# A change to a kernel

A Trainium2 kernel in raw Bass. Each change is traced through the code before it is run; then its result is given, and at the end why.

## The inputs

From the reference program:

~~~python
D_MODEL = 1024
BATCH = 1
SEQ = 512
DEPTH = 2
DEC_BATCH = 8
DEC_SEQ = 8
PAST_LEN = 2048
PAGE_SIZE = 128
N_MIXERS = 2
N_ATTN_LAYERS = (DEPTH + 1) // 2
N_GLA_LAYERS = DEPTH // 2
EPS = 1e-6
WINDOW = 128
HEAD_DIM = 64
N_HEADS = D_MODEL // HEAD_DIM
N_KV_HEADS = 4
GROUP = N_HEADS // N_KV_HEADS
Q_DIM = N_HEADS * HEAD_DIM
KV_DIM = N_KV_HEADS * HEAD_DIM
GLA_HEADS = 4
GLA_DK = D_MODEL // 2
GLA_DV = D_MODEL
GLA_DK_HEAD = GLA_DK // GLA_HEADS
GLA_DV_HEAD = GLA_DV // GLA_HEADS
GLA_GATE_RANK = 16
GLA_GATE_NORMALIZER = 16.0
GLA_CHUNK = 64
GLA_IN_DIM = 2 * GLA_DK + 2 * GLA_DV + GLA_GATE_RANK
D_FF = -(-(8 * D_MODEL) // (3 * 256)) * 256
kernel_name = 'swa_gla_hybrid_decode_step'
_drawn_inputs = setup_inputs
def setup_inputs(seed: int = 0) -> dict:
    key = jax.random.key(seed)
    ks = jax.random.split(key, 18)
    f32 = jnp.float32
    nrm = lambda k, shape, scale: jax.random.normal(k, shape, f32) * scale
    return {
        'x_prompt': nrm(ks[0], (BATCH, SEQ, D_MODEL), 1.0),
        'x_sample': nrm(ks[1], (DEC_BATCH, DEC_SEQ, D_MODEL), 1.0),
        'cache_k': nrm(ks[2], (N_ATTN_LAYERS, DEC_BATCH, WINDOW, N_KV_HEADS, HEAD_DIM), 1.0),
        'cache_v': nrm(ks[3], (N_ATTN_LAYERS, DEC_BATCH, WINDOW, N_KV_HEADS, HEAD_DIM), 1.0),
        'state_gla': nrm(ks[4], (N_GLA_LAYERS, DEC_BATCH, GLA_HEADS, GLA_DK_HEAD, GLA_DV_HEAD), 1.0),
        'norm_mix': 1.0 + nrm(ks[5], (DEPTH, D_MODEL), 0.05),
        'norm_ffn': 1.0 + nrm(ks[6], (DEPTH, D_MODEL), 0.05),
        'norm_final': 1.0 + nrm(ks[7], (D_MODEL,), 0.05),
        'w_attn_in': nrm(ks[8], (N_ATTN_LAYERS, D_MODEL, Q_DIM + 2 * KV_DIM), D_MODEL ** -0.5),
        'w_attn_out': nrm(ks[9], (N_ATTN_LAYERS, Q_DIM, D_MODEL), Q_DIM ** -0.5),
        'attn_sinks': nrm(ks[10], (N_ATTN_LAYERS, N_HEADS), 0.5),
        'w_gla_in': nrm(ks[11], (N_GLA_LAYERS, D_MODEL, GLA_IN_DIM), D_MODEL ** -0.5),
        'w_gla_gate_up': nrm(ks[12], (N_GLA_LAYERS, GLA_GATE_RANK, GLA_DK), GLA_GATE_RANK ** -0.5),
        'b_gla_gate': nrm(ks[13], (N_GLA_LAYERS, GLA_DK), 0.1),
        'gla_out_norm': 1.0 + nrm(ks[14], (N_GLA_LAYERS, GLA_DV_HEAD), 0.05),
        'w_gla_out': nrm(ks[15], (N_GLA_LAYERS, GLA_DV, D_MODEL), GLA_DV ** -0.5),
        'w_ffn_in': nrm(ks[16], (DEPTH, D_MODEL, 2 * D_FF), D_MODEL ** -0.5),
        'w_ffn_out': nrm(ks[17], (DEPTH, D_FF, D_MODEL), D_FF ** -0.5),
    }
def setup_inputs(seed=0):
    import zlib
    import numpy as np
    out = dict(_drawn_inputs(seed))
    spreads = {}
    factors = {}
    for name, (base, spread) in spreads.items():
        noise = np.random.default_rng([zlib.crc32(name.encode()), seed]).standard_normal(out[name].shape)
        drawn = base * np.exp(spread * noise) if base else spread * noise
        out[name] = __import__('jax').numpy.asarray(drawn.astype(out[name].dtype))
    for name, factor in factors.items():
        out[name] = (out[name] * factor).astype(out[name].dtype)
    return out
~~~

## The kernel

This version passes the check below. Parts that the changes do not touch are left out, as marked.

~~~python
from contextlib import ExitStack
import numpy as np
import concourse.bass as bass
from concourse import mybir
F32 = mybir.dt.float32
FR = mybir.dt.float32r
BF16 = mybir.dt.bfloat16
U8 = mybir.dt.uint8
WIDTH = {F32: 4, FR: 4, BF16: 2, U8: 1}
ALU = mybir.AluOpType
ACT = mybir.ActivationFunctionType
P = 128
# ... lines 13 to 15 left out
NB, NT = 8, 8
NS_TOK = NB * NT
N = NP_TOK + NS_TOK
H = N // 2
NQB = NP_TOK // P
TT = NQB + 1
WIN = 128
HD = 64
NKV, GRP = 4, 4
CTX = WIN + NT
# ... lines 26 to 47 left out
        self.sem = sem
# ... lines 49 to 57 left out
class Chain:
    def __init__(self, eng, sem):
        self.eng, self.sem, self.n = eng, sem, 0
    def link(self, ins):
        self.n += 1
        ins.then_inc(self.sem, 1)
        self.eng.wait_ge(self.sem, self.n)
# ... lines 65 to 99 left out
def build(nc, io):
    with ExitStack() as es:
        def sem(name):
            return es.enter_context(nc.semaphore(name))
        arena = es.enter_context(nc.sbuf_tensor("arena", [P, 212800], U8))
        here = [16512]
        def at(name, off, shape, dt=F32):
# ... lines 107 to 123 left out
        ident = sb("ident", [P, P])
# ... lines 125 to 135 left out
        rd = sb("rd", [P, 2, 2])
        bm = sb("bm", [P, 4, NB])
# ... lines 138 to 140 left out
        km1 = sb("km1", [NS_TOK, NB])
# ... lines 142 to 153 left out
        QT = at("QT", r1, [P, 8, N])
        KT = at("KT", r1 + 18432, [P, 2, N])
        V = at("V", r1 + 23040, [P, TT, 256])
        OS = at("OS", r1 + 28160, [P, 2, 256])
        pn = at("pn", r1 + 30208, [P, 2, NB, NT])
        bias = at("bias", r2, [P, 16, 256])
        sbias = at("sbias", r2 + 16384, [P, 2, CTX])
        ktx = at("ktx", r2 + 17472, [P, 2, NB, CTX])
        PTs = at("PTs", r2 + 26176, [P, 2, 4, P])
        Vc = at("Vc", tail, [P, NB, 256])
        SC = at("SC", tail + 8192, [P, 2, 2, 260])
# ... lines 165 to 176 left out
        S = at("S", r2 + 11776, [P, NCH, DV])
        qm = at("qm", r2 + 19968, [P, NB, NB, NT])
        km = at("km", r2 + 22016, [NS_TOK, NB, P])
        og = at("og", r2 + 26112, [P, TT, DV])
        rz = at("rz", tail, [P, N])
        S0 = at("S0", tail + 2304, [P, NB, DV])
        cm = at("cm", tail + 10496, [P, 4 * P], U8)
        cms = at("cms", tail + 11008, [NS_TOK, NS_TOK], U8)
        eye8 = at("eye8", tail + 11072, [P, NB, NB])
        scanm = at("scanm", tail + 11328, [P, N], BF16)
        QS = sq
        gd = sq
        junk = acc
        ps = es.enter_context(nc.psum_tensor("ps", [P, 8, 512], F32))
        s_x = [sem(f"x_loaded{c}") for c in range(KC)]
        s_gain = sem("gains_loaded")
        s_const = sem("constants_loaded")
        s_attc = sem("attention_tables_loaded")
        s_glac = sem("gla_tables_loaded")
        s_out = sem("outputs_stored")
        arrived = [sem(f"weights_arrived{i}") for i in range(STAGE)]
        zeroed = sem("zero_written")
        hi_split = sem("weights_hi_split")
        act_split = sem("weights_hi_split_by_scalar")
        w_split = sem("weights_split")
        w_used = sem("blocks_done")
        x_new, sq_done, hi_done = sem("x_updated"), sem("squares_done"), sem("x_hi_done")
        acc_done, lo_done = sem("squares_added"), sem("x_lo_done")
        norm_mm, std_done, rbc_done = sem("norm_summed"), sem("rms_done"), sem("inv_rms_done")
        tile_read = Tally(sem("tile_read"), tiles_in_order())
        g_read, u_read = [sem("g_read0"), sem("g_read1")], [sem("u_read0"), sem("u_read1")]
        silu_done = [sem("silu_done0"), sem("silu_done1")]
        h_hi, h_lo = [sem("h_hi0"), sem("h_hi1")], [sem("h_lo0"), sem("h_lo1")]
        d_mul = [sem("down_scaled0"), sem("down_scaled1")]
# ... lines 211 to 219 stand in the diff
        gp = Tally(sem("gla_tensor"), gla_tensor_events())
        gv = Tally(sem("gla_vector"), gla_vector_events())
        ga = Tally(sem("gla_scalar"), gla_scalar_events())
        v_read = Tally(sem("v_tiles_read"), [(part, t) for part in range(3) for t in range(TT)])
        block = es.enter_context(nc.Block())
        def pair(b):
            return ps[:, b:b + 2, 0:H]
        def cols(t, c):
            return t[:, c, :].rearrange("p (a n) -> p a n", a=2)
        def halves(t):
            return t[:, :].rearrange("p (a n) -> p a n", a=2)
        @block.sync
        def _(sp):
            w = io["w_blocks"]
            sp.dma_start(wst[:, 0, :], w[0]).then_inc(arrived[0], 16)
            for n in range(1, STAGE):
                if n == 2:
                    for c in range(2, KC):
                        sp.dma_start(x[:, c, :], io["x"][:, c, :]).then_inc(s_x[c], 16)
                sp.dma_start(wst[:, n, :], w[n]).then_inc(arrived[n], 16)
                if n == 2:
                    consts = (("epsc", epsc), ("mean1", mean1), ("ident", ident), ("sinkp", sinkp), ("sinks", sinks),
                              ("bm", bm), ("bgate", bgate), ("gnorm", gnorm), ("wup", wup), ("km1", km1))
# ... lines 243 to 290 left out
        def _(pe):
            mm = nc.tensor.matmul
            def three(out, stat, mov, start, stop):
                mm(out, stat[0], mov[0], start=start, stop=False)
                mm(out, stat[0], mov[1], start=False, stop=False)
                return mm(out, stat[1], mov[0], start=False, stop=stop)
            def feature_block(b, slot, src, c0, nch, first, last, fresh=None, part=None):
                lo, hi = part or (0, nch)
                for c in range(lo, hi):
# ... lines 300 to 302 left out
                    for a in range(2):
                        s = slice(a * H, (a + 1) * H)
                        ins = three(ps[:, b + a, 0:H], (whi[:, slot, w], wlo[:, slot, w]),
                                    (src[0][:, c0 + c, s], src[1][:, c0 + c, s]),
# ... lines 307 to 314 left out
            def norm_sums(k, b, columns):
# ... lines 316 to 318 left out
                for a in range(2):
                    ins = mm(ps[:, b + a, 0:H], mean1[:, :], acc[:, a * H:(a + 1) * H], start=True, stop=True)
                if columns:
                    for t in range(TT):
                        m = min(P, N - t * P)
                        ins = mm(ps[0:m, 2, 2 * t:2 * t + 2], acc[:, t * P:t * P + m], mean1[:, 0:2],
# ... lines 325 to 334 left out
                            pe.wait_ge(lo_done, KC * fresh + k + 1)
                        if k == norm_before:
                            norm_sums(fresh, 0, True)
                        w = slice(c * width, (c + 1) * width)
                        for t in range(TT):
                            m = min(P, N - t * P)
                            tok = slice(t * P, t * P + m)
                            ins = three(ps[0:m, 3 + t, 0:width], (xhi[:, k, tok], xlo[:, k, tok]),
                                        (whi[:, n % RING, w], wlo[:, n % RING, w]), k == 0, k == KC - 1)
                    ins.then_inc(w_used, 1)
            v_blocks(B_V0, 2, 256, fresh=0, norm_before=KC - 1)
            pe.wait_ge(std_done, 1)
            tile(B_K, 0, xs)
            pe.wait_ge(v_read.sem, v_read[0, 0])
            tile(B_K + 1, 2, xs)
            tile(B_Q, 0, xs, before=("K", 0))
            pe.wait_ge(v_read.sem, v_read[0, TT - 1])
            pe.wait_ge(tile_read.sem, tile_read["K", 1])
            def scores(s):
                par = s % 2
                if s >= 2:
                    pe.wait_ge(sm_done, s - 1)
                if s < 32:
                    n, i = divmod(s, NQB)
                    pe.wait_ge(tile_read.sem, tile_read["Q", n])
                    k0 = (i - 1) * P if i else 0
# ... lines 361 to 367 stand in the diff
                    if s == 32:
                        pe.wait_ge(tile_read.sem, tile_read["Q", 7])
                        pe.wait_ge(s_ktx, 3)
                    q = slice(HD * e, HD * e + HD)
                    for b2 in range(2):
                        b = 2 * pb + b2
# ... lines 374 to 427 stand in the diff
                if n + 1 < 8:
                    blk = B_Q + n + 1
                    if i == 0:
                        pe.wait_ge(w_split, blk + 1)
                        pe.wait_ge(tile_read.sem, tile_read["Q", n])
                    ins = feature_block(0, blk % RING, xs, 0, KC, True, True, part=(2 * i, 2 * i + 2))
                    if i == NQB - 1:
                        ins.then_inc(w_used, 1)
                if s < 40:
                    scores(s)
                if 1 <= s < 41:
# ... lines 439 to 445 stand in the diff
                if m >= 2:
                    pe.wait_ge(x_new, m - 1)
                tile(B_O0 + m, 2 * (m % 2), hs)
            def ffn(l):
                k = 2 * l + 1
                pe.wait_ge(w_split, B_F1[l] + 1)
                pe.wait_ge(x_new, KC * k - 1)
                feature_block(0, B_F1[l] % RING, xs, 0, KC, True, True, fresh=k).then_inc(w_used, 1)
                norm_sums(k, 4, False)
                pe.wait_ge(w_split, B_F1[l] + 2)
                pe.wait_ge(x_new, KC * k)
                feature_block(2, (B_F1[l] + 1) % RING, xs, 0, KC, True, True).then_inc(w_used, 1)
                with pe.Fori(1, FC) as f:
                    for u in range(2):
                        pe.wait_ge(w_split, f * 2 + (B_F1[l] + u + 1))
                        pe.wait_ge([g_read, u_read][u][l], f)
                        feature_block(2 * u, (B_F1[l] + u) % RING, xs, 0, KC, True, True).then_inc(w_used, 1)
# ... lines 463 to 490 left out
            def gate_pre(h):
# ... lines 492 to 494 left out
                    pe.wait_ge(gv.sem, gv["on", h - 2] if h > 1 else gv["z", 0])
                for a in range(2):
                    ins = mm(ps[:, 4 + a, 0:H], wup[:, h, :], gd[0:RANK, a * H:(a + 1) * H], start=True, stop=True)
                ins.then_inc(gp.sem, gp.one("z", h))
            def scores_and_keys(h):
# ... lines 500 to 504 left out
                for t in range(NQB):
                    ts = slice(t * P, (t + 1) * P)
                    ins = mm(ps[:, 6, ts], k1[:, ts], q1[:, ts], start=True, stop=True)
                ins.then_inc(gp.sem, gp.one("at", h))
                mm(ps[0:NS_TOK, 7, 0:NS_TOK], k1[:, NP_TOK:N], q1[:, NP_TOK:N], start=True,
                   stop=True).then_inc(gp.sem, gp.one("ats", h))
                for t in range(NQB):
                    ts = slice(t * P, (t + 1) * P)
                    ins = mm(ps[:, 4, ts], k2[:, ts], ident[:, :], start=True, stop=True, is_transpose=True)
                ins.then_inc(gp.sem, gp.one("ke", h))
                mm(ps[0:NS_TOK, 5, 0:P], k2[:, NP_TOK:N], ident[:, :], start=True, stop=True,
                   is_transpose=True).then_inc(gp.sem, gp.one("kes", h))
            def state_updates(h):
                pe.wait_ge(ga.sem, ga["ke", h])
                pe.wait_ge(gv.sem, gv["ats", h])
                for u, (b, c) in enumerate(((6, 0), (7, 1), (4, 4), (5, 5))):
                    for i in range(2):
                        r = slice(CH * (c % 2), CH * (c % 2) + CH)
                        ins = mm(ps[:, b, i * DV:(i + 1) * DV], ke[r, (c + 2 * i) // 2, :],
                                 VG[r, (c + 2 * i) // 2, h * DV:(h + 1) * DV], start=True, stop=True)
                    ins.then_inc(gp.sem, gp.one(f"u{u}", h))
            def outputs(h):
                pe.wait_ge(gv.sem, gv["sb", h])
                for o in range(2):
                    for i in range(2):
                        t = 2 * o + i
                        out = slice(i * DV, (i + 1) * DV)
                        mm(ps[:, 6 + o, out], AT[:, t, :], VG[:, t, h * DV:(h + 1) * DV], start=True,
                           stop=False, skip_group_check=True)
                        for c in (2 * t, 2 * t + 1):
                            if c:
                                r = slice(CH * (c % 2), CH * (c % 2) + CH)
                                ins = mm(ps[r, 6 + o, out], q2[:, c * CH:(c + 1) * CH], S[:, c - 1, :],
# ... lines 538 to 541 left out
                mm(ps[0:NS_TOK, 4, 0:DV], AT[0:NS_TOK, NQB, 0:NS_TOK],
                   VG[0:NS_TOK, NQB, h * DV:(h + 1) * DV], start=True, stop=False)
                for b in range(NB):
                    ins = mm(ps[0:NS_TOK, 4, 0:DV], qm[:, b, :, :], S0[:, b, :], start=False,
                             stop=(b == NB - 1))
                ins.then_inc(gp.sem, gp.one("os", h))
            def sequence_updates(h):
                pe.wait_ge(gv.sem, gv["km", h])
                for i, b in enumerate((5, 6, 7, 4)):
                    if i == 1:
                        pe.wait_ge(ga.sem, ga["og", h])
                    for e in range(2):
                        ins = mm(ps[:, b, e * DV:(e + 1) * DV], km[:, 2 * i + e, :],
                                 VG[0:NS_TOK, NQB, h * DV:(h + 1) * DV], start=True, stop=True)
                    ins.then_inc(gp.sem, gp.one(f"v{i}", h))
            def turn_outputs(h):
                pe.wait_ge(gv.sem, gv["on", h])
                for d in range(2):
                    for t in range(NQB):
                        ins = mm(ps[:, 6 + d, t * P:(t + 1) * P], og[:, t, d * P:(d + 1) * P], ident[:, :],
                                 start=True, stop=True, is_transpose=True)
                    ins.then_inc(gp.sem, gp.one(f"y{d}", h))
                for d in range(2):
                    ins = mm(ps[:, 5, YS + d * NS_TOK:YS + (d + 1) * NS_TOK], og[0:NS_TOK, NQB, d * P:(d + 1) * P],
                             ident[0:NS_TOK, 0:NS_TOK], start=True, stop=True, is_transpose=True)
# ... lines 567 to 571 left out
            def project_out(m, c0, c1):
                if c0 == 0:
# ... lines 574 to 576 left out
                ins = feature_block(2 * m, (B_O1 + m) % RING, hs, 0, KC, True, True, part=(c0, c1))
# ... lines 578 to 612 left out
        def _(dve):
            chain = Chain(dve, v_chain)
            tt, ts, stt = nc.vector.tensor_tensor, nc.vector.tensor_scalar, nc.vector.scalar_tensor_tensor
# ... lines 616 to 621 left out
            def prepare(k, m, first=False):
                if k < 4:
                    dve.wait_ge(hi_done, m + (KC * k + 1))
                    stt(chunk(xlo, m), chunk(x, m), gain(k, m), raw(chunk(xhi, m)), ALU.mult,
# ... lines 626 to 631 left out
                else:
                    dve.wait_ge(acc_done, m + KC * k)
                    tt(acc[:, :], acc[:, :], sq[:, :], ALU.add).then_inc(acc_done, 1)
            def inv_rms(k, columns):
                dve.wait_ge(std_done, k + 1)
                ins = nc.vector.reciprocal(rbc[:, :], std[:, :])
                if columns:
                    nc.vector.reciprocal(rcol[:, 0:NQB], scol[:, 0:NQB])
                    ins = nc.vector.reciprocal(rcol[0:NS_TOK, NQB:TT], scol[0:NS_TOK, NQB:TT])
                ins.then_inc(rbc_done, 1)
                dve.wait_ge(rbc_done, k + 1)
            def read_values(part, last_block, dst, c0, width):
                dve.wait_ge(w_used, last_block + 1)
                for t in range(TT):
                    m = min(P, N - t * P)
                    ts(dst[0:m, t, c0:c0 + width], ps[0:m, 3 + t, 0:width], rcol[0:m, t:t + 1], None,
                       ALU.mult).then_inc(v_read.sem, v_read.one(part, t))
            def read_tile(key, n, b, dst, scale=None):
                dve.wait_ge(w_used, n + 1)
                ins = (tt(dst, pair(b), halves(rbc), ALU.mult) if scale is None else
                       stt(dst, pair(b), scale, halves(rbc), ALU.mult, ALU.mult))
                ins.then_inc(tile_read.sem, tile_read.one(*key))
            dve.wait_ge(arrived[0], 16)
            chain.link(nc.vector.tensor_copy(whi[:, 0, :], wst[:, 0, :]))
            tt(wlo[:, 0, :], wst[:, 0, :], raw(whi[:, 0, :]), ALU.subtract).then_inc(w_split, 1)
# ... lines 657 to 660 left out
            dve.wait_ge(s_const, 16 * N_CONST)
            inv_rms(0, True)
            read_values(0, B_V0 + 1, V, 0, 256)
            for t in range(2):
                read_tile(("K", t), B_K + t, 2 * t, cols(KT, t))
            dve.wait_ge(s_attc, 16 * N_ATTC)
            dve.wait_ge(tile_read.sem, tile_read["K", 1])
            nc.vector.tensor_copy(ktx[:, :, :, WIN:CTX],
                                  KT[:, :, NP_TOK:N].rearrange("p t (b k) -> p t b k", b=NB)).then_inc(s_ktx, 1)
            read_tile(("Q", 0), B_Q, 0, cols(QT, 0), HD ** -0.5)
            def biased(s):
                par = s % 2
                if s >= 2:
                    dve.wait_ge(pt_done, s - 1)
                if s < 32:
                    n, i = divmod(s, NQB)
                    c0 = 0 if i else P
                    nc.vector.tensor_copy(SC[:, par, :, 256:257], sinkp[:, n, :].unsqueeze(2))
# ... lines 679 to 685 stand in the diff
                else:
                    e = s % 2
# ... lines 688 to 710 stand in the diff
                src = ps[q, s % 2, t * P:(t + 1) * P].rearrange("p (b g j k) -> p g b j k", b=2, g=2, j=GRP)[:, t]
                tok = slice(NP_TOK + 2 * NT * pb, NP_TOK + 2 * NT * (pb + 1))
                return src, [o[q, GRP * t:GRP * (t + 1), tok].rearrange("p j (b k) -> p b j k", b=2)
                             for o in (hhi, hlo)]
            for s in range(43):
                n, i = divmod(s, NQB)
                if n + 1 < 8 and i == NQB - 1:
                    read_tile(("Q", n + 1), B_Q + n + 1, 0, cols(QT, n + 1), HD ** -0.5)
                    if (n + 1) % GRP == GRP - 1:
                        t = (n + 1) // GRP
                        dve.wait_ge(tile_read.sem, tile_read["Q", n + 1])
                        for b in range(NB):
                            tok = slice(NP_TOK + b * NT, NP_TOK + (b + 1) * NT)
                            c = 32 * (NB * t + b)
# ... lines 725 to 742 stand in the diff
                        src, (hi, lo) = sample_views(s - 3, t)
                        ins = tt(lo, src, raw(hi), ALU.subtract)
                    ins.then_inc(o_lo, 1)
            def add_projection(b0, k, m):
                dve.wait_ge(w_used, b0 + m + 1)
                tt(cols(x, m), pair(2 * (m % 2)), cols(x, m), ALU.add).then_inc(x_new, 1)
                prepare(k, m, m == 0)
            for m in range(KC):
                add_projection(B_O0, 1, m)
            def ffn(l):
                k = 2 * l + 1
                inv_rms(k, False)
                def hidden(f, first):
                    dve.wait_ge(w_used, f * 2 + (B_F1[l] + 1))
                    if not first:
                        dve.wait_ge(silu_done[l], f)
                    tt(halves(gs), pair(0), halves(rbc), ALU.mult).then_inc(g_read[l], 1)
                    dve.wait_ge(w_used, f * 2 + (B_F1[l] + 2))
                    dve.wait_ge(silu_done[l], f + 1)
                    tt(halves(h32), pair(2), halves(sg), ALU.mult).then_inc(u_read[l], 1)
                    dve.wait_ge(h_hi[l], f + 1)
                    tt(chunk(hlo, f), h32[:, :], raw(chunk(hhi, f)), ALU.subtract).then_inc(h_lo[l], 1)
# ... lines 765 to 767 left out
                def down(m, odd, first):
                    dve.wait_ge(w_used, m * 3 + (B_F2[l] + 3))
                    tt(halves(gs), pair(2 * odd), halves(rbc), ALU.mult).then_inc(d_mul[l], 1)
                    dve.wait_ge(d_mul[l], m + 1)
                    tt(chunk(x, m), gs[:, :], chunk(x, m), ALU.add).then_inc(x_new, 1)
# ... lines 773 to 779 left out
            chain.link(nc.vector.memset(AT[:, :, :], 0.0))
# ... lines 781 to 783 left out
            tt(gd[0:RANK, :].rearrange("p (a n) -> p a n", a=2), ps[0:RANK, 0:2, 0:H],
               rbc[0:RANK, :].rearrange("p (a n) -> p a n", a=2),
               ALU.mult).then_inc(tile_read.sem, tile_read.one("gate", 0))
# ... lines 787 to 789 left out
            nc.vector.tensor_copy(cms[:, :], k1[0:NS_TOK, 0:NS_TOK])
            chain.link(nc.vector.tensor_copy(scanm[:, :], q2[:, :]))
            def prompt_view(t):
                return t[:, 0:NP_TOK].rearrange("p (c k) -> p c k", k=CH)
            def sample_view(t):
                return t[:, NP_TOK:N].rearrange("p (c k) -> p c k", k=NT)
            def sig(ins, key, h):
                ins.then_inc(gv.sem, gv.one(key, h))
            def gates(h):
# ... lines 799 to 801 left out
                ts(halves(t1), pair(4), bgate[:, h:h + 1], None, ALU.add).then_inc(gv.sem, gv.one("z", h))
            def decay(h):
# ... lines 804 to 806 left out
                nc.vector.tensor_tensor_scan(bb[:, h % 2, :], scanm[:, :], t1[:, :], 0.0, ALU.mult,
                                             ALU.add).then_inc(gv.sem, gv.one("scan", h))
            def decayed(h):
                b = bb[:, h % 2, :]
                dve.wait_ge(gv.sem, gv["scan", h])
                for view, k in ((prompt_view, CH), (sample_view, NT)):
                    ins = tt(view(t1), view(b), view(b)[:, :, k // 2:k // 2 + 1].to_broadcast([P, 8, k]), ALU.subtract)
                ins.then_inc(gv.sem, gv.one("d1", h))
                for view, k in ((prompt_view, CH), (sample_view, NT)):
                    ins = tt(view(t2), view(b)[:, :, k - 1:k].to_broadcast([P, 8, k]), view(b), ALU.subtract)
# ... lines 817 to 819 left out
                tt(q1[:, :], q1[:, :], QK[:, 2 * h, :], ALU.mult).then_inc(gv.sem, gv.one("q1", h))
                dve.wait_ge(ga.sem, ga["e2", h])
                tt(k1[:, :], k1[:, :], QK[:, 2 * h + 1, :], ALU.mult).then_inc(gv.sem, gv.one("k1", h))
                dve.wait_ge(ga.sem, ga["ek", h])
                tt(k2[:, :], k2[:, :], QK[:, 2 * h + 1, :], ALU.mult).then_inc(gv.sem, gv.one("k2", h))
            def carried(h):
                dve.wait_ge(ga.sem, ga["e3", h])
                tt(q2[:, :], q2[:, :], QK[:, 2 * h, :], ALU.mult).then_inc(gv.sem, gv.one("q2", h))
# ... lines 828 to 843 left out
            def turned_outputs(h):
                dve.wait_ge(silr_done, 2 * h + 2)
                dve.wait_ge(gp.sem, gp["ys", h])
                for d, y in enumerate((t1, t2)):
                    stt(y[:, 0:NP_TOK], ps[:, 6 + d, :], gnorm[:, d:d + 1], silr[:, 2 * h + d, 0:NP_TOK],
                        ALU.mult, ALU.mult)
                    ins = stt(y[:, NP_TOK:N], ps[:, 5, YS + d * NS_TOK:YS + (d + 1) * NS_TOK], gnorm[:, d:d + 1],
                              silr[:, 2 * h + d, NP_TOK:N], ALU.mult, ALU.mult)
                sig(ins, "yt", h)
                dve.wait_ge(ga.sem, ga["hi", h])
                for d, y in enumerate((t1, t2)):
                    ins = tt(hlo[:, 2 * h + d, :], y[:, :], raw(hhi[:, 2 * h + d, :]), ALU.subtract)
                sig(ins, "lo", h)
            def masked_scores(h):
                if h:
                    dve.wait_ge(gp.sem, gp["os", h - 1])
                dve.wait_ge(gp.sem, gp["at", h])
# ... lines 861 to 863 left out
                sig(nc.vector.copy_predicated(AT[0:NS_TOK, NQB, 0:NS_TOK], cms[:, :],
                                              ps[0:NS_TOK, 7, 0:NS_TOK]), "ats", h)
            def by_sequence(h):
                dve.wait_ge(gv.sem, gv["q2", h])
                sig(tt(qm[:, :, :, :], sample_view(q2).unsqueeze(1).to_broadcast([P, NB, NB, NT]),
                       eye8[:, :, :].unsqueeze(3).to_broadcast([P, NB, NB, NT]), ALU.mult), "qm", h)
# ... lines 870 to 872 left out
                sig(tt(km[:, :, :], ke[0:NS_TOK, NQB, :].unsqueeze(1).to_broadcast([NS_TOK, NB, P]),
                       km1[:, :].unsqueeze(2).to_broadcast([NS_TOK, NB, P]), ALU.mult), "km", h)
            def states(h):
                if h:
                    dve.wait_ge(s_sp, 16 * h)
                for c in range(NCH):
# ... lines 879 to 884 left out
                    else:
                        ins = stt(S[:, c, :], S[:, c - 1, :], dcol[:, h % 2, c:c + 1], u, ALU.mult, ALU.add)
# ... lines 887 to 891 left out
                    else:
                        chain.link(ins)
            def sequence_states(h):
                dve.wait_ge(gp.sem, gp["v3", h])
                for b in range(NB):
                    ins = stt(S0[:, b, :], S0[:, b, :], dcol[:, h % 2, 8 + b:9 + b],
                              ps[:, (5, 6, 7, 4)[b // 2], (b % 2) * DV:(b % 2 + 1) * DV], ALU.mult, ALU.add)
                sig(ins, "v", h)
            def normed(h):
                dve.wait_ge(ga.sem, ga["rt", h])
                nc.vector.reciprocal(ss[:, 1, 0:NQB], ss[:, 1, 0:NQB])
                sig(nc.vector.reciprocal(ss[0:NS_TOK, 1, NQB:TT], ss[0:NS_TOK, 1, NQB:TT]), "rs", h)
                dve.wait_ge(gv.sem, gv["rs", h])
                for t in range(TT):
                    m = P if t < NQB else NS_TOK
                    ins = ts(og[0:m, t, :], og[0:m, t, :], ss[0:m, 1, t:t + 1], None, ALU.mult)
# ... lines 908 to 940 left out
            for m in range(KC):
                stt(x[:, m, :], x[:, m, :], gains[:, 4, m:m + 1], rbc[:, :], ALU.mult, ALU.mult).then_inc(y_done, 1)
        @block.scalar
        def _(act):
            chain = Chain(act, a_chain)
            fn = nc.scalar.activation
# ... lines 947 to 950 left out
            def prepare(k, m, first=False):
                if k:
                    act.wait_ge(x_new, m + (KC * (k - 1) + 1))
                if k < 4:
                    fn(chunk(xhi, m), chunk(x, m), ACT.Copy, scale=gain(k, m)).then_inc(hi_done, 1)
                if k or not first:
                    act.wait_ge(acc_done, m + KC * k)
                fn(sq[:, :] if isinstance(m, int) else sq[:, :].unsqueeze(1), chunk(x, m),
                   ACT.Square).then_inc(sq_done, 1)
            def rms(k, b, columns):
                act.wait_ge(norm_mm, k + 1)
                ins = fn(halves(std), pair(b), ACT.Sqrt, bias=epsc[:, :])
                if columns:
                    fn(scol[:, 0:NQB], ps[:, 2, 0:2 * NQB].rearrange("p (t e) -> p t e", e=2)[:, :, 0], ACT.Sqrt,
                       bias=epsc[:, :])
                    ins = fn(scol[0:NS_TOK, NQB:TT], ps[0:NS_TOK, 2, 2 * NQB:2 * NQB + 1], ACT.Sqrt,
                             bias=epsc[0:NS_TOK, :])
# ... lines 968 to 977 left out
            for dst, name in ((ktx[:, :, :, 0:WIN], "ktx"), (bias[:, :, :], "bias"), (sbias[:, :, :], "sbias"),
                              (Vc[:, :, :], "vc")):
                act.dma_start(dst, io[name]).then_inc(s_attc, 16)
            act.dma_start(io["k_kept"], io["k_cache"][:, NT:WIN, :]).then_inc(s_out, 16)
            act.dma_start(io["v_kept"], io["v_cache"][:, NT:WIN, :]).then_inc(s_out, 16)
            act.wait_ge(tile_read.sem, tile_read["K", 1])
            act.dma_start(io["k_new"], KT[:, :, NP_TOK - WIN:N]).then_inc(s_out, 16)
            act.dma_start(io["v_new"][0:P, :], V[:, NQB - 1, :]).then_inc(s_out, 16)
            act.dma_start(io["v_new"][P:P + NS_TOK, :], V[0:NS_TOK, NQB, :]).then_inc(s_out, 16)
            def exps(s):
                par = s % 2
                act.wait_ge(sm_done, s + 1)
                if s < 32:
                    c0 = 0 if s % NQB else P
                    for hd in range(2):
                        ins = fn(SC[:, par, hd, c0:257], SC[:, par, hd, c0:257], ACT.Exp, bias=nm[:, par, hd:hd + 1],
                                 accum_out=dn[:, par, hd:hd + 1])
                else:
                    ins = fn(SC[:, par, 0, 0:CTX + 1], SC[:, par, 0, 0:CTX + 1], ACT.Exp, bias=nm[:, par, 0:1],
                             accum_out=dn[:, par, 0:1])
                ins.then_inc(ex_done, 1)
            def turned(s):
                par = s % 2
                act.wait_ge(pt_done, s + 1)
# ... lines 1002 to 1025 stand in the diff
                        src = ps[q, e, t * P:(t + 1) * P].rearrange("p (b g j k) -> p g b j k", b=2, g=2, j=GRP)[:, t]
                        tok = slice(NP_TOK + 2 * NT * pb, NP_TOK + 2 * NT * (pb + 1))
                        ins = fn(hhi[q, GRP * t:GRP * (t + 1), tok].rearrange("p j (b k) -> p b j k", b=2), src,
                                 ACT.Copy)
                    ins.then_inc(o_hi, 1)
            for m in range(KC):
                prepare(1, m, m == 0)
            def ffn(l):
                k = 2 * l + 1
                rms(k, 4, False)
                def hidden(f, first):
                    act.wait_ge(g_read[l], f + 1)
                    if not first:
                        act.wait_ge(u_read[l], f)
                    fn(sg[:, :], gs[:, :], ACT.Silu).then_inc(silu_done[l], 1)
                    act.wait_ge(u_read[l], f + 1)
                    fn(chunk(hhi, f), h32[:, :] if isinstance(f, int) else h32[:, :].unsqueeze(1),
                       ACT.Copy).then_inc(h_hi[l], 1)
                n0 = B_F1[l] + 2
                def split(j, r=0):
# ... lines 1046 to 1048 left out
                    fn(whi[:, n % RING, :], wst[:, n % STAGE, :], ACT.Copy).then_inc(act_split, 1)
# ... lines 1050 to 1065 left out
            for dst, name in ((q1[:, 0:NQB * P], "cm"), (k1[0:NS_TOK, 0:NS_TOK], "cms"), (q2[:, :], "scanm"),
# ... lines 1067 to 1070 left out
            def log_term(h):
                act.wait_ge(gv.sem, gv["z", h])
                fn(t2[:, :], t1[:, :], ACT.Abs).then_inc(ga.sem, ga.one("abs", h))
                act.wait_ge(ga.sem, ga["abs", h])
                fn(t2[:, :], t2[:, :], ACT.Exp, scale=-1.0).then_inc(ga.sem, ga.one("exp", h))
                act.wait_ge(ga.sem, ga["exp", h])
                fn(t2[:, :], t2[:, :], ACT.Ln, bias=1.0).then_inc(ga.sem, ga.one("ln", h))
            def decays(h):
# ... lines 1079 to 1082 left out
                fn(q1[:, :], t1[:, :], ACT.Exp, scale=g).then_inc(ga.sem, ga.one("e1", h))
                fn(k1[:, :], t1[:, :], ACT.Exp, scale=-g).then_inc(ga.sem, ga.one("e2", h))
                act.wait_ge(gv.sem, gv["d2", h])
                fn(k2[:, :], t2[:, :], ACT.Exp, scale=g).then_inc(ga.sem, ga.one("ek", h))
                fn(dcol[:, h % 2, 0:8], b[:, CH - 1:NP_TOK:CH], ACT.Exp, scale=g)
                fn(dcol[:, h % 2, 8:16], b[:, NP_TOK + NT - 1:N:NT], ACT.Exp, scale=g
                   ).then_inc(ga.sem, ga.one("dec", h))
            def decay_in(h):
# ... lines 1091 to 1093 left out
                fn(q2[:, :], bb[:, h % 2, :], ACT.Exp, scale=1.0 / 16.0).then_inc(ga.sem, ga.one("e3", h))
# ... lines 1095 to 1097 left out
            def output_hi(h):
                act.wait_ge(gv.sem, gv["yt", h])
                for d, y in enumerate((t1, t2)):
                    ins = fn(hhi[:, 2 * h + d, :], y[:, :], ACT.Copy)
                ins.then_inc(ga.sem, ga.one("hi", h))
            def turned_keys(h):
# ... lines 1104 to 1106 left out
                fn(ke[:, 0:NQB, :], ps[:, 4, :].rearrange("p (t k) -> p t k", k=P), ACT.Copy)
                act.wait_ge(gp.sem, gp["kes", h])
                fn(ke[0:NS_TOK, NQB, :], ps[0:NS_TOK, 5, 0:P], ACT.Copy).then_inc(ga.sem, ga.one("ke", h))
            def outputs(h):
                for o in range(2):
                    act.wait_ge(gp.sem, gp[f"o{o}", h])
                    fn(og[:, 2 * o:2 * o + 2, :], ps[:, 6 + o, :].rearrange("p (t k) -> p t k", k=DV), ACT.Copy)
                act.wait_ge(gp.sem, gp["os", h])
                fn(og[0:NS_TOK, NQB, :], ps[0:NS_TOK, 4, 0:DV], ACT.Copy).then_inc(ga.sem, ga.one("og", h))
                act.wait_ge(ga.sem, ga["og", h])
                for t in range(TT):
                    m = P if t < NQB else NS_TOK
                    ins = fn(junk[0:m, 0:DV], og[0:m, t, :], ACT.Square, accum_out=ss[0:m, 0, t:t + 1])
                    if t < TT - 1:
                        chain.link(ins)
                ins.then_inc(ga.sem, ga.one("sq", h))
                act.wait_ge(ga.sem, ga["sq", h])
                fn(ss[:, 1, 0:NQB], ss[:, 0, 0:NQB], ACT.Sqrt, scale=1.0 / DV, bias=epsc[:, :])
                fn(ss[0:NS_TOK, 1, NQB:TT], ss[0:NS_TOK, 0, NQB:TT], ACT.Sqrt, scale=1.0 / DV,
                   bias=epsc[0:NS_TOK, :]).then_inc(ga.sem, ga.one("rt", h))
            for h in range(GH):
                ahead = head_blocks(h)
                nxt = h + 1 < GH
                for j in range(4):
                    if j < len(ahead) and ahead[j][0] == "r":
                        act.wait_ge(tile_read.sem, tile_read[ahead[j]])
                        fn(silr[:, ahead[j][1], :], rz[:, :], ACT.Silu).then_inc(silr_done, 1)
# ... lines 1134 to 1163 left out
def tables():
# ... lines 1165 to 1168 left out
    t["ident"] = np.eye(P, dtype=f)
    dist = np.arange(P)[:, None] + WIN - np.arange(2 * WIN)[None]
    ok = (dist >= 0) & (dist <= WIN)
    heads = [8 * (n // 4) + 4 * hd + n % 4 for n in range(8) for hd in range(2)]
    t["bias"] = np.stack([np.where(ok, -SLOPES[h] * dist.astype(f), f(NEG)).astype(f) for h in heads], 1)
    rows = np.arange(P)
    gg, j, tok = rows // 32 % 2, rows // 8 % 4, rows % 8
    dist = tok[:, None] + WIN - np.arange(CTX)[None]
    ok = (dist >= 0) & (dist <= WIN)
    t["sbias"] = np.stack([np.where(ok, -SLOPES[4 * (2 * gg + e) + j][:, None] * dist.astype(f), f(NEG)).astype(f)
                           for e in range(2)], 1)
    t["bm"] = np.stack([(2 * pb + rows // 64)[:, None] == np.arange(NB)[None] for pb in range(4)], 1).astype(f)
    t["km1"] = (np.arange(NS_TOK)[:, None] // NT == np.arange(NB)[None]).astype(f)
    s, q = np.arange(P)[:, None], np.arange(P)[None]
    t["cm"] = np.tile(((s // CH == q // CH) & (s <= q)).astype(f), (1, 4))
    s, q = np.arange(NS_TOK)[:, None], np.arange(NS_TOK)[None]
    t["cms"] = ((s // NT == q // NT) & (s <= q)).astype(f)
    t["eye8"] = np.broadcast_to(np.eye(NB, dtype=f), (P, NB, NB)).copy()
    n = np.arange(N)
    starts = np.where(n < NP_TOK, n % CH == 0, (n - NP_TOK) % NT == 0)
# ... lines 1189 to 1193 left out
def weight_blocks(w_attn_in, w_attn_out, w_gla_in, w_gla_out, w_ffn_in, w_ffn_out):
# ... lines 1195 to 1210 left out
    add(tiles_of(wi[:, :1024].reshape(D, 2, 2, 4, HD).transpose(0, 1, 3, 2, 4).reshape(D, D)))
    add(tiles_of(wo.reshape(2, 2, 4, HD, D).transpose(0, 2, 1, 3, 4).reshape(D, D)))
# ... lines 1213 to 1227 left out
def kernel(x_prompt, x_sample, cache_k, cache_v, state_gla, norm_mix, norm_ffn, norm_final,
# ... lines 1229 to 1237 left out
    feed["x"] = by_feature(np.concatenate([x_prompt[0], x_sample.reshape(NS_TOK, D)], 0))
# ... lines 1239 to 1247 left out
    feed["k_cache"] = cache_k[0].reshape(NB, WIN, 256)
    feed["v_cache"] = cache_v[0].reshape(NB, WIN, 256)
    feed["ktx"] = cache_k[0].reshape(NB, WIN, 2, P).transpose(3, 2, 0, 1)
    feed["vc"] = cache_v[0].reshape(NB, WIN, 256).transpose(1, 0, 2)
# ... lines 1252 to 1256 left out
    outs = {"y": (P, KC, N), "k_new": (P, 2, WIN + NS_TOK), "v_new": (WIN + NS_TOK, 256),
            "k_kept": (NB, WIN - NT, 256), "v_kept": (NB, WIN - NT, 256),
            "s_prompt": (GH, DK, DV), "s_sample": (GH, DK, NB, DV)}
# ... lines 1260 to 1265 left out
    k_new = got["k_new"].transpose(2, 1, 0).reshape(WIN + NS_TOK, 256)
    heads = lambda a: np.ascontiguousarray(a).reshape(a.shape[:-1] + (NKV, HD))[None]
    def window(kept, new):
        return heads(np.concatenate([kept, new[WIN:].reshape(NB, NT, 256)], 1))
    return (np.ascontiguousarray(y[:NP_TOK])[None], np.ascontiguousarray(y[NP_TOK:]).reshape(NB, NT, D),
            heads(k_new[:WIN][None]), heads(got["v_new"][:WIN][None]),
# ... lines 1272 to 1274 left out
~~~

## The check

Each version is built for the chip and then run in the instruction-level simulator with its race detector on. The run must end, and the outputs must be finite and agree with the reference within bounds. A version can fail by a data race, a semaphore race, a deadlock, NaN or inf, wrong values, a read of memory that it has not written, or a refusal by the build. The simulator fills memory that was never written with NaN and refuses most reads of bytes that still belong to an earlier tile.

## Change 1, to the kernel above

~~~diff
--- before.py
+++ after.py
@@ -211,9 +211,9 @@
         y_done, s_y = sem("y_done"), sem("y_stored")
         v_chain, a_chain = sem("vector_chain"), sem("scalar_chain")
         s_ktx = sem("new_keys_placed")
-        sc_done, sm_done, ex_done, pr_done = sem("scores_done"), sem("scores_biased"), sem("exp_done"), sem("probs_done")
-        pt_done, pt_read, pv_done = sem("probs_turned"), sem("probs_turned_copied"), sem("pv_done")
-        os_done, ot_done = sem("sample_o_copied"), sem("sample_o_turned")
+        sc_done, sm_done, ex_done, pn_done = sem("scores_done"), sem("scores_biased"), sem("exp_done"), sem("new_keys_part_done")
+        pt_done, pt_read, pv_done = sem("exp_turned"), sem("exp_turned_copied"), sem("pv_done")
+        os_done, ot_done = sem("attn_o_scaled"), sem("attn_o_turned")
         o_hi, o_lo = sem("attn_o_hi"), sem("attn_o_lo")
         silr_done = sem("silu_r_done")
         s_s0in, s_s0out, s_sp = sem("sample_states_loaded"), sem("sample_states_stored"), sem("prompt_state_stored")
@@ -361,7 +361,7 @@
                     c0 = 0 if i else P
                     for hd in range(2):
                         q = slice(HD * hd, HD * hd + HD)
-                        ins = mm(ps[:, 3 + 2 * par + hd, c0:256], QT[q, n, i * P:(i + 1) * P],
+                        ins = mm(ps[:, 3 + par, 256 * hd + c0:256 * hd + 256], QT[q, n, i * P:(i + 1) * P],
                                  KT[q, n // GRP, k0:(i + 1) * P], start=True, stop=True)
                 else:
                     pb, e = divmod(s - 32, 2)
@@ -374,54 +374,60 @@
                         for gg in range(2):
                             r = 32 * (2 * b2 + gg)
                             c = 32 * (NB * gg + b)
-                            ins = mm(ps[r:r + 32, 3 + 2 * par, 0:CTX], QS[q, c:c + 32],
+                            ins = mm(ps[r:r + 32, 3 + par, 0:CTX], QS[q, c:c + 32],
                                      ktx[q, gg, b, :], start=True, stop=True)
                 ins.then_inc(sc_done, 1)
             def turn(s):
                 par = s % 2
-                pe.wait_ge(pr_done, s + 1)
-                if s >= 1:
-                    pe.wait_ge(pt_read, s)
+                if s >= 2:
+                    pe.wait_ge(pt_read, s - 1)
                 if s < 32:
+                    pe.wait_ge(ex_done, s + 1)
                     for hd in range(2):
                         for kc in range(0 if s % NQB else 1, 2):
-                            ins = mm(ps[:, 7, (2 * hd + kc) * P:(2 * hd + kc + 1) * P],
+                            ins = mm(ps[:, 5 + par, (2 * hd + kc) * P:(2 * hd + kc + 1) * P],
                                      SC[:, par, hd, kc * P:(kc + 1) * P], ident[:, :], start=True, stop=True,
                                      is_transpose=True)
                 else:
-                    mm(ps[:, 7, 0:P], SC[:, par, 0, 0:P], ident[:, :], start=True, stop=True, is_transpose=True)
-                    ins = mm(ps[0:NS_TOK, 7, P:2 * P], pn[:, par, :, :], ident[:, :],
+                    pe.wait_ge(pn_done, s - 31)
+                    mm(ps[:, 5 + par, 0:P], SC[:, par, 0, 0:P], ident[:, :], start=True, stop=True, is_transpose=True)
+                    ins = mm(ps[0:NS_TOK, 5 + par, P:2 * P], pn[:, par, :, :], ident[:, :],
                              start=True, stop=True, is_transpose=True)
                 ins.then_inc(pt_done, 1)
             def values(s):
                 par = s % 2
                 pe.wait_ge(pt_read, s + 1)
+                if s:
+                    pe.wait_ge(os_done, s)
                 if s < 32:
                     n, i = divmod(s, NQB)
-                    if i == 0 and n >= 1:
-                        pe.wait_ge(o_lo, n)
                     for hd in range(2):
                         g = 2 * (n // GRP) + hd
                         for kc in range(0 if i else 1, 2):
-                            ins = mm(ps[HD * hd:HD * hd + HD, 2, i * P:(i + 1) * P],
-                                     V[:, i - 1 + kc, g * HD:(g + 1) * HD], PTs[:, par, 2 * hd + kc, :],
-                                     start=(kc == 0 or i == 0), stop=(kc == 1))
+                            ins = mm(ps[:, 7, HD * hd:HD * (hd + 1)], PTs[:, par, 2 * hd + kc, :],
+                                     V[:, i - 1 + kc, g * HD:(g + 1) * HD], start=(kc == 0 or i == 0), stop=(kc == 1))
                 else:
-                    pe.wait_ge(o_lo, 8) if s == 32 else pe.wait_ge(os_done, s - 32)
                     pb = (s - 32) // 2
                     for b2 in range(2):
-                        mm(ps[64 * b2:64 * b2 + 64, 2, 0:256], PTs[:, par, 0, 64 * b2:64 * b2 + 64],
+                        mm(ps[64 * b2:64 * b2 + 64, 7, 0:256], PTs[:, par, 0, 64 * b2:64 * b2 + 64],
                            Vc[:, 2 * pb + b2, :], start=True, stop=False)
-                    ins = mm(ps[:, 2, 0:256], PTs[0:NS_TOK, par, 1, :], V[0:NS_TOK, NQB, :], start=False, stop=True)
+                    ins = mm(ps[:, 7, 0:256], PTs[0:NS_TOK, par, 1, :], V[0:NS_TOK, NQB, :], start=False, stop=True)
                 ins.then_inc(pv_done, 1)
             def turn_out(s):
                 par = s % 2
-                pe.wait_ge(os_done, s - 31)
-                if s >= 34:
-                    pe.wait_ge(o_lo, 8 + s - 33)
-                for t in range(2):
-                    ins = mm(ps[:, par, t * P:(t + 1) * P], OS[:, par, t * P:(t + 1) * P], ident[:, :],
-                             start=True, stop=True, is_transpose=True)
+                pe.wait_ge(os_done, s + 1)
+                if s < 32:
+                    n, i = divmod(s, NQB)
+                    if i == 0 and n:
+                        pe.wait_ge(o_lo, n)
+                    ins = mm(ps[:, 2, i * P:(i + 1) * P], OS[:, par, 0:P], ident[:, :], start=True, stop=True,
+                             is_transpose=True)
+                else:
+                    if s >= 34:
+                        pe.wait_ge(o_lo, 8 + s - 33)
+                    for t in range(2):
+                        ins = mm(ps[:, par, t * P:(t + 1) * P], OS[:, par, t * P:(t + 1) * P], ident[:, :],
+                                 start=True, stop=True, is_transpose=True)
                 ins.then_inc(ot_done, 1)
             for s in range(43):
                 n, i = divmod(s, NQB)
@@ -439,7 +445,7 @@
                     turn(s - 1)
                 if 2 <= s < 42:
                     values(s - 2)
-                if s >= 35:
+                if s >= 3:
                     turn_out(s - 3)
             pe.wait_ge(o_lo, 16)
             for m in range(KC):
@@ -679,7 +685,7 @@
                     dve.wait_ge(sc_done, s + 1)
                     for hd in range(2):
                         ins = nc.vector.tensor_tensor_reduce(
-                            SC[:, par, hd, c0:256], ps[:, 3 + 2 * par + hd, c0:256], bias[:, 2 * n + hd, c0:256],
+                            SC[:, par, hd, c0:256], ps[:, 3 + par, 256 * hd + c0:256 * hd + 256], bias[:, 2 * n + hd, c0:256],
                             1.0, sinkp[:, n, hd:hd + 1], ALU.add, ALU.max, mx[:, par, hd:hd + 1])
                     chain.link(ins)
                     ts(nm[:, par, :], mx[:, par, :], -1.0, None, ALU.mult).then_inc(sm_done, 1)
@@ -688,23 +694,29 @@
                     nc.vector.tensor_copy(SC[:, par, 0, CTX:CTX + 1], sinks[:, e:e + 1])
                     dve.wait_ge(sc_done, s + 1)
                     chain.link(nc.vector.tensor_tensor_reduce(
-                        SC[:, par, 0, 0:CTX], ps[:, 3 + 2 * par, 0:CTX], sbias[:, e, :],
+                        SC[:, par, 0, 0:CTX], ps[:, 3 + par, 0:CTX], sbias[:, e, :],
                         1.0, sinks[:, e:e + 1], ALU.add, ALU.max, mx[:, par, 0:1]))
                     ts(nm[:, par, 0:1], mx[:, par, 0:1], -1.0, None, ALU.mult).then_inc(sm_done, 1)
-            def probs(s):
+            def inverse_sums(s):
                 par = s % 2
                 dve.wait_ge(ex_done, s + 1)
                 if s < 32:
-                    c0 = 0 if s % NQB else P
                     chain.link(nc.vector.reciprocal(rd[:, par, :], dn[:, par, :]))
-                    for hd in range(2):
-                        ins = ts(SC[:, par, hd, c0:256], SC[:, par, hd, c0:256], rd[:, par, hd:hd + 1], None, ALU.mult)
-                    ins.then_inc(pr_done, 1)
                 else:
+                    tt(pn[:, par, :, :], SC[:, par, 0, WIN:CTX].unsqueeze(1).to_broadcast([P, NB, NT]),
+                       bm[:, (s - 32) // 2, :].unsqueeze(2).to_broadcast([P, NB, NT]), ALU.mult).then_inc(pn_done, 1)
                     chain.link(nc.vector.reciprocal(rd[:, par, 0:1], dn[:, par, 0:1]))
-                    chain.link(ts(SC[:, par, 0, 0:CTX], SC[:, par, 0, 0:CTX], rd[:, par, 0:1], None, ALU.mult))
-                    tt(pn[:, par, :, :], SC[:, par, 0, WIN:CTX].unsqueeze(1).to_broadcast([P, NB, NT]),
-                       bm[:, (s - 32) // 2, :].unsqueeze(2).to_broadcast([P, NB, NT]), ALU.mult).then_inc(pr_done, 1)
+            def scaled(s):
+                par = s % 2
+                dve.wait_ge(pv_done, s + 1)
+                if s >= 2:
+                    dve.wait_ge(ot_done, s - 1)
+                if s < 32:
+                    tt(OS[:, par, 0:P].rearrange("p (h d) -> p h d", h=2),
+                       ps[:, 7, 0:P].rearrange("p (h d) -> p h d", h=2),
+                       rd[:, par, :].unsqueeze(2).to_broadcast([P, 2, HD]), ALU.mult).then_inc(os_done, 1)
+                else:
+                    ts(OS[:, par, :], ps[:, 7, 0:256], rd[:, par, 0:1], None, ALU.mult).then_inc(os_done, 1)
             def sample_views(s, t):
                 e, pb = s % 2, (s - 32) // 2
                 q = slice(HD * e, HD * e + HD)
@@ -725,18 +737,16 @@
                             ins = nc.vector.tensor_copy(QS[:, c:c + 32].rearrange("p (j k) -> p j k", j=GRP),
                                                         QT[:, GRP * t:GRP * (t + 1), tok])
                         ins.then_inc(s_ktx, 1)
+                if 1 <= s < 41:
+                    inverse_sums(s - 1)
                 if s < 40:
                     biased(s)
-                    probs(s)
-                if s >= 5 and (s - 5) % NQB == 0 and (s - 5) // NQB < 8:
-                    n = (s - 5) // NQB
+                if 2 <= s < 42:
+                    scaled(s - 2)
+                if s >= 6 and s % NQB == 2 and s < 38:
+                    n = (s - 6) // NQB
                     dve.wait_ge(o_hi, n + 1)
                     tt(hlo[:, n, 0:NP_TOK], ps[:, 2, :], raw(hhi[:, n, 0:NP_TOK]), ALU.subtract).then_inc(o_lo, 1)
-                if s >= 34 and s < 42:
-                    dve.wait_ge(pv_done, s - 1)
-                    if s >= 36:
-                        dve.wait_ge(ot_done, s - 35)
-                    nc.vector.tensor_copy(OS[:, s % 2, :], ps[:, 2, 0:256]).then_inc(os_done, 1)
                 if s >= 35:
                     dve.wait_ge(o_hi, 8 + s - 34)
                     for t in range(2):
@@ -1002,24 +1012,24 @@
                 if s >= 2:
                     act.wait_ge(pv_done, s - 1)
                 if s < 32 and s % NQB:
-                    ins = fn(PTs[:, par, :, :], ps[:, 7, :].rearrange("p (u k) -> p u k", k=P), ACT.Copy)
+                    ins = fn(PTs[:, par, :, :], ps[:, 5 + par, :].rearrange("p (u k) -> p u k", k=P), ACT.Copy)
                 elif s < 32:
-                    ins = fn(PTs[:, par, 1::2, :], ps[:, 7, :].rearrange("p (u k) -> p u k", k=P)[:, 1::2, :], ACT.Copy)
+                    ins = fn(PTs[:, par, 1::2, :], ps[:, 5 + par, :].rearrange("p (u k) -> p u k", k=P)[:, 1::2, :], ACT.Copy)
                 else:
-                    fn(PTs[:, par, 0, :], ps[:, 7, 0:P], ACT.Copy)
-                    ins = fn(PTs[0:NS_TOK, par, 1, :], ps[0:NS_TOK, 7, P:2 * P], ACT.Copy)
+                    fn(PTs[:, par, 0, :], ps[:, 5 + par, 0:P], ACT.Copy)
+                    ins = fn(PTs[0:NS_TOK, par, 1, :], ps[0:NS_TOK, 5 + par, P:2 * P], ACT.Copy)
                 ins.then_inc(pt_read, 1)
             for s in range(43):
+                if 1 <= s < 41:
+                    turned(s - 1)
                 if s < 40:
                     exps(s)
-                if 1 <= s < 41:
-                    turned(s - 1)
-                if s >= 5 and (s - 5) % NQB == 0 and (s - 5) // NQB < 8:
-                    n = (s - 5) // NQB
-                    act.wait_ge(pv_done, NQB * (n + 1))
+                if s >= 6 and s % NQB == 2 and s < 38:
+                    n = (s - 6) // NQB
+                    act.wait_ge(ot_done, NQB * (n + 1))
                     fn(hhi[:, n, 0:NP_TOK], ps[:, 2, :], ACT.Copy).then_inc(o_hi, 1)
                 if s >= 35:
-                    act.wait_ge(ot_done, s - 34)
+                    act.wait_ge(ot_done, s - 2)
                     for t in range(2):
                         e, pb = (s - 3) % 2, (s - 35) // 2
                         q = slice(HD * e, HD * e + HD)
~~~

### Trace

1. The diff, hunk by hunk.
- Semaphores: `pr_done` goes and `pn_done` comes; `os_done` and `ot_done` now count every step.
- `scores`: the prompt output moves from bank `3 + 2 * par + hd` to bank `3 + par`, columns `256 * hd`. Samples use bank `3 + par`.
- `turn`: output in bank `5 + par`, and the waits change.
- `values`: output is token-major in bank 7, waiting on `os_done`.
- `turn_out`: runs for all 40 steps; prompt goes to bank 2, samples to banks 0 and 1.
- Vector: `probs` splits into `inverse_sums` and `scaled`; the `hlo` split moves to s = 6, 10, ..., 34.
- Scalar: reads follow the banks, `turned` comes before `exps`, and the `ot_done` counts change.

2. Can the score banks be overwritten early? `scores(s)` waits `sm_done, s - 1`. At s=2 that is 1, from `biased(0)`, the reader of bank 3. At s=17 the wait is 16, so `biased(15)` has finished with bank 4. At s=39 it is 38, so `biased(37)` is done. Cross-engine reuse is ordered.

3. What do the two prompt score matmuls do to each other? At s=0, `q` is partitions 0:64 for hd=0 and 64:128 for hd=1. `QT[q, n, ...]` and `KT[q, n // GRP, ...]` therefore contract K=64 in row tiles 0 and 64. Both outputs are 128 partitions of bank 3, at columns 128:256 and 384:512 (`c0 = P`). At s=1 they are bank 4, columns 0:256 and 256:512. At s=31 they are again bank 4. Only `ins.then_inc(sc_done, 1)` after the second signals anything; no wait stands between the two.

4. Does queue order close that? The Trainium skill's PSUM page says that different row tiles may not access one bank at the same time, that software must keep them apart, and that two TensorE writes from different row tiles of one mode into one bank and quadrant collide even at disjoint columns. Its tensor-engine page says that matmuls on distinct row groups run concurrently, about 4 ns apart. In-order start and end therefore still leaves overlap. The old index gave hd=0 bank 3 and hd=1 bank 4 at even steps, and banks 5 and 6 at odd ones. The new index puts both in one bank, in all four quadrants, hundreds of columns long. This is a bank conflict present from s=0.

5. Is the same mixing found elsewhere? Sample scores use one `e` per step, so rows 0:64 only in bank 3 and 64:128 only in bank 4; the 32-row outputs are column tiles. In `state_updates`, bank 6 takes c=0 and 2 (rows 0:64) and bank 7 takes c=1 and 3 (rows 64:128), one row half per bank. `values` for samples follows K=128 matmuls with one on partitions 0:64; those row sets overlap and are not two disjoint tiles. Only the prompt scores pair disjoint row tiles in one bank with no wait between.

6. Is `turn` ordered? `turn(0)` waits `ex_done` 1 and writes columns 128:256 and 384:512 of bank 5; `turned(0)` reads only `1::2`. `turn(2)` waits `pt_read` 1, so bank 5 is free. `turn(32)` waits `pn_done` 1, raised after the Vector engine has waited `ex_done` 33. `turn(39)` waits `pn_done` 8, the eighth and last. SC is rewritten by `biased(s)` only after `pt_done, s - 1`, that is after `turn(s-2)`.

7. Does bank 7 hold? `values(1)` waits `os_done` 1, from `scaled(0)`; `values(39)` waits 39. For hd=0 at i>0, kc=0 starts and kc=1 ends; hd=1's start then clears the bank's bits, when the hd=0 group is complete, and data is kept. At i=0 only kc=1 runs, with `start` true. Output width is 64 per head, 128 in total, matching `OS[:, par, 0:P]`. Contraction is over keys, giving query partitions, which `turn_out` transposes back to feature rows.

8. Is `rd` right when `scaled` reads it? Vector iteration s runs `inverse_sums(s-1)`, `biased(s)`, `scaled(s-2)`. At s=4, rd[1] holds step 3 while `scaled(2)` reads rd[0], written and chain-waited at s=3. rd[0] is rewritten at s=5, after that read. `dn` parity 0 is rewritten by `exps(2)` after `sm_done` 3, which follows the chained reciprocal of step 0. The normalisation covers both heads through `rd[:, par, :]`, and the sample form multiplies 256 columns by one scalar.

9. Does `OS` reuse hold? `scaled(2)` waits `ot_done` 1, from `turn_out(0)`; `scaled(39)` waits 38. `turn_out(s)` waits `os_done, s + 1`. The operands fit: a PSUM input, an SBUF broadcast and an fp32 SBUF output.

10. Bank 2 and the splits. The Scalar engine at s=6 waits `ot_done` 4, meaning `turn_out(3)`, issued by TensorE in iteration 6. Vector waits `o_hi` 1, then raises `o_lo` 1. `turn_out(4)`, in iteration 7, waits `o_lo` 1. In the middle, `turn_out(16)` waits 4, raised at s=18. The last split, s=34, waits `ot_done` 32 and raises `o_lo` 8. Samples: at s=35 Scalar waits 33, from `turn_out(32)`; `turn_out(34)` waits `o_lo` 9, raised at s=35; s=42 brings `o_lo` to 16.

11. Could the reordering deadlock? In iteration s, `inverse_sums(s-1)` needs `exps(s-1)`, which needs `biased(s-1)`. `turned(s-1)` needs `turn(s-1)`, which needs `scores(s)`, needing only `biased(s-2)`. `values(s-2)` needs `turned(s-2)` and `scaled(s-3)`. `scaled(s-2)` needs `values(s-2)` and `turn_out(s-4)`. Every edge points to an earlier item, so no cycle is seen.

12. Weighing. The pipeline counts, tile reuse and arithmetic close. What remains is step 4: two adjacent matmuls from row tiles 0 and 64 write one PSUM bank and the same quadrants, starting with the first score step, and nothing orders them. The forecast is a PSUM bank conflict, met before any later value could matter. The residual doubt is whether the detector follows row tiles within one engine.

Verdict before the run: it fails with a data race (chance of passing: 17 in 100).

### Result

The version failed with a data race.

~~~text
PsumBankConflict: PSUM bank conflict (core 0): PE WRITE(ps) and the earlier PE WRITE(ps) both use PSUM bank 3, partitions 0-31, and nothing orders them: the earlier instruction is PE instruction #284 and engine PE is only synchronized with PE instructions through #271. PSUM collision: two Tensor Engine matmuls from different row tiles (stationary operands at SBUF partitions 0 and 64, tiling mode 64x128) write the same PSUM bank quadrant (partitions 0-127 and 0-127) without ordering. The PE array runs different row tiles of one tiling mode concurrently; on trn2 this is NRT error 1004 (PSUM_COLLISION) at 4 or more fp32 columns per matmul and silently wrong sums at 1-2 columns.
Prior Instruction I-708 :  PE Matmult wait:S[tile_read]>=3 out=[dt.float32@ps_set+1664:[[4096, 128], [1, 128]]] in=[dt.float32@KT_83_set:[[1152, 64], [1, 128]], dt.float32@QT_82_set:[[4608, 64], [1, 128]]] start_tensor_calc=True stop_tensor_calc=True tile_size=(64, 128) tile_position=(0, 0) 
Current Instruction I-709 :  PE Matmult out=[dt.float32@ps_set+1920:[[4096, 128], [1, 128]]] in=[dt.float32@KT_83_set+73728:[[1152, 64], [1, 128]], dt.float32@QT_82_set+294912:[[4608, 64], [1, 128]]] start_tensor_calc=True stop_tensor_calc=True tile_size=(64, 128) tile_position=(64, 0)  update:S[scores_done]++1
~~~

## Trying a fix

Steps 3 and 4 found this fault. I-708 and I-709 are the `hd` 0 and 1 matmuls of `scores(0)`, row tiles (0, 0) and (64, 0), outputs at bytes 1664 and 1920 of bank 3. A repair must give each row half its own bank and order bank reuse after the Vector read.

~~~diff
--- before.py
+++ after.py
@@ -353,6 +353,6 @@
             def scores(s):
                 par = s % 2
-                if s >= 2:
-                    pe.wait_ge(sm_done, s - 1)
+                if s:
+                    pe.wait_ge(sm_done, s)
                 if s < 32:
                     n, i = divmod(s, NQB)
@@ -362,5 +362,5 @@
                     for hd in range(2):
                         q = slice(HD * hd, HD * hd + HD)
-                        ins = mm(ps[:, 3 + par, 256 * hd + c0:256 * hd + 256], QT[q, n, i * P:(i + 1) * P],
+                        ins = mm(ps[:, 3 + hd, 256 * par + c0:256 * par + 256], QT[q, n, i * P:(i + 1) * P],
                                  KT[q, n // GRP, k0:(i + 1) * P], start=True, stop=True)
                 else:
@@ -686,5 +686,5 @@
                     for hd in range(2):
                         ins = nc.vector.tensor_tensor_reduce(
-                            SC[:, par, hd, c0:256], ps[:, 3 + par, 256 * hd + c0:256 * hd + 256], bias[:, 2 * n + hd, c0:256],
+                            SC[:, par, hd, c0:256], ps[:, 3 + hd, 256 * par + c0:256 * par + 256], bias[:, 2 * n + hd, c0:256],
                             1.0, sinkp[:, n, hd:hd + 1], ALU.add, ALU.max, mx[:, par, hd:hd + 1])
                     chain.link(ins)
~~~

Bank 3 now receives only row tile 0 and bank 4 only row tile 64, in prompt and sample steps. Each step from s=1 to s=32 reuses a bank of the previous one, so `scores(s)` waits for `sm_done` s, raised by `biased(s - 1)`. That needs only `scores(s - 1)` and earlier items, so no cycle arises. The tighter wait gives up overlap of scores and biasing. The remaining risk is a fault later in the new pipeline that the first error hid. Chance of passing: 85 in 100.

The patched version failed with a data race.

~~~text
RaceCondition: Single-core race (core 0)
WRITE(rd_69) without proper synchronization with prior op READ(rd_69) which is DVE instruction #51, but this WRITE is only synchronized with DVE instructions through #50.
Prior Instruction I-5633 : DVE TensorTensor wait:S[pv_done]>=1 out=[dt.float32@OS_85_set:[[512, 128], [1, 128]]] in=[dt.float32@ps_set+3584:[[4096, 128], [1, 128]], dt.float32@rd_69_set:[[4, 128], [1, 2], [0, 64]]] op=AluOpType.mult  update:S[attn_o_scaled]++1
Current Instruction I-5637 : DVE Reciprocal wait:S[exp_done]>=3 out=[dt.float32@rd_69_set:[[4, 128], [1, 2]]] in=[dt.float32@dn_68_set:[[4, 128], [1, 2]]]  update:S[vector_chain]++1
~~~

### A second try, on top of the first

The run shows the bank conflict gone and a second fault that it hid. I-5633 is `scaled(0)`, DVE #51: it waits `pv_done` 1 and reads `rd[:, 0, :]`. I-5637 is the reciprocal of `inverse_sums(2)`, which waits `ex_done` 3 and overwrites that parity. Vector iteration 2 ends with `scaled(0)` and iteration 3 opens with `inverse_sums(2)`; no wait on #51 lies between, so DVE is synchronized only through #50. Step 8 took program order as enough. Change 1 set this off by deferring the scaling and letting `rd` live two steps. Before each rewrite from step 2 on, `inverse_sums(s)` must see `os_done` at s - 1, the count raised by `scaled(s - 2)`. The same wait serves prompt and sample steps. Rewrites of `mx` are covered by chain links, and those of `OS` by `ot_done`.

~~~diff
--- before.py
+++ after.py
@@ -700,4 +700,6 @@
             def inverse_sums(s):
                 par = s % 2
+                if s >= 2:
+                    dve.wait_ge(os_done, s - 1)
                 dve.wait_ge(ex_done, s + 1)
                 if s < 32:
~~~

`os_done` s - 1 means `scaled(s - 2)` has finished reading the parity of `rd` that the reciprocal rewrites. That instruction stands earlier in the Vector queue, so the wait cannot deadlock. At s=2 the count is 1 and at s=39 it is 38, both reached in the preceding iteration. `pn`, `dn`, `nm`, `SC` and `PTs` are guarded by waits or chain links. The residual risk is a later reuse around the sample steps or left-out lines. Chance of passing: 86 in 100.

The patched version passed the check.

The run confirms both mends together under the check; the patched version was not run on a chip. It cures both faults, giving up the overlap of `scores(s)` with `biased(s - 1)`; from s=33, `sm_done` s - 1 would do. The first try errs: 1664 and 1920 are not "bytes" of bank 3, but element offsets in a row of `ps`. Nor was "its own bank" a must: a wait between the matmuls could serve. The second try errs in saying that iteration 3 "opens with `inverse_sums(2)`": it opens with `read_tile(("Q", 1), ...)`, whose wait on `w_used` does not cover `scaled(0)`.

## Why change 1 failed

The deciding rule stands in the message and on the PSUM page of the Trainium skill: different row tiles of one tiling mode may not write one bank and quadrant unordered, because the array runs them concurrently. Before the change, the two heads of a step had separate banks.

The second fault has its own rule: for two Vector instructions like these, the check accepts the rewrite of bytes that the earlier one reads only once that read is known to be finished, and issue order does not show it. Before the change, `probs(s)` rewrote `rd` after `biased(s)` had waited `pt_done` s - 1. That count follows `turn(s - 2)`, which had waited for `pr_done` s - 1, raised after the last use of that parity of `rd`. The deferred scaling left this chain.

A chip would be harmed by the first fault: the message and the skill give error 1004 at 4 or more fp32 columns, and these outputs have 128 or 256 columns.

The trace in hindsight. The forecast was right for the first failure. Steps 3 and 4 decided it, and the result settles step 12's doubt about the detector.

Step 4 says the page has row tiles "collide even at disjoint columns". The page says that of pairs of different engines; for row tiles it says the same bank. The message's pair does have disjoint columns.

Step 8's "rd[0] is rewritten at s=5, after that read" rests on issue order alone. The second run refused this already at the first rewrite, in Vector iteration 3, where only `read_tile(("Q", 1), ...)` stands between `scaled(0)` and `inverse_sums(2)`. So step 12's claim that tile reuse closes was wrong too. The patched version adds `dve.wait_ge(os_done, s - 1)` in `inverse_sums`.

Step 11 says `scores(s)` is "needing only `biased(s-2)`". It also waits on `tile_read["Q", n]`, and at s=32 on `tile_read["Q", 7]` and `s_ktx` 3; Vector raises these before the loop or in earlier iterations.

To carry over. When a change packs several matmul outputs into one PSUM bank and quadrant, compare the start partitions of their operands: different row tiles of one tiling mode need different banks or quadrants, or a wait or an explicit drain between them, even when their columns are disjoint. When it also defers a reader, check that a wait covers that read before the next rewrite, on the same engine too.
